# A change to a kernel

A Trainium2 kernel in raw Bass. Each change is traced through the code before it is run; then its result is given, and at the end why.

## The inputs

From the reference program:

~~~python
D_MODEL = 1024
BATCH = 1
SEQ = 256
DEPTH = 1
HEAD_DIM = 64
MOBA_HEADS = 8
MOBA_BLOCK = 256
MOBA_TOPK = 3
MOBA_Q_CHUNK = 16
SWA_Q_HEADS = 8
SWA_KV_HEADS = 2
SWA_WINDOW = 128
MEM_LEN = 256
XATTN_HEADS = 4
XATTN_HEAD_DIM = 128
N_GROUPS = 4
EXPERTS_PER_GROUP = 8
EXPERT_TOPK = 2
D_EXPERT = 256
RMS_EPS = 1e-6
NEG = -1e30
MOBA_WIDTH = MOBA_HEADS * HEAD_DIM
SWA_Q_WIDTH = SWA_Q_HEADS * HEAD_DIM
SWA_KV_WIDTH = SWA_KV_HEADS * HEAD_DIM
IN_SPLITS = (MOBA_WIDTH, MOBA_WIDTH, MOBA_WIDTH,
             SWA_Q_WIDTH, SWA_KV_WIDTH, SWA_KV_WIDTH,
             D_MODEL, D_MODEL)
IN_WIDTH = sum(IN_SPLITS)
kernel_name = "hybrid_moba_swa_gated_hiermoe"
_drawn_inputs = setup_inputs
def setup_inputs(seed: int = 0) -> dict:
    key = jax.random.key(seed)
    ks = jax.random.split(key, 24)
    L, D = DEPTH, D_MODEL
    f32 = jnp.float32
    nrm = lambda k, shape, fan_in: jax.random.normal(k, shape, f32) * (fan_in ** -0.5)
    gain = lambda k, shape: 1.0 + 0.02 * jax.random.normal(k, shape, f32)
    return {
        "x": jax.random.normal(ks[0], (BATCH, SEQ, D), f32),
        "mem": jax.random.normal(ks[1], (BATCH, MEM_LEN, D), f32),
        "mix_norm_g": gain(ks[2], (L, D)),
        "w_in": nrm(ks[3], (L, D, IN_WIDTH), D),
        "moba_out_w": nrm(ks[4], (L, MOBA_WIDTH, D), MOBA_WIDTH),
        "swa_out_w": nrm(ks[5], (L, SWA_Q_WIDTH, D), SWA_Q_WIDTH),
        "swa_sinks": 0.5 * jax.random.normal(ks[6], (L, SWA_Q_HEADS), f32),
        "mix_out_w": nrm(ks[7], (L, D, D), D),
        "xattn_norm_g": gain(ks[8], (L, D)),
        "mem_norm_g": gain(ks[9], (L, D)),
        "xattn_wq": nrm(ks[10], (L, D, XATTN_HEADS * XATTN_HEAD_DIM), D),
        "xattn_wkv": nrm(ks[11], (L, D, 2 * XATTN_HEADS * XATTN_HEAD_DIM), D),
        "xattn_wo": nrm(ks[12], (L, XATTN_HEADS * XATTN_HEAD_DIM, D), XATTN_HEADS * XATTN_HEAD_DIM),
        "ffn_norm_g": gain(ks[13], (L, D)),
        "router_group_w": nrm(ks[14], (L, D, N_GROUPS), D),
        "router_group_b": 0.01 * jax.random.normal(ks[15], (L, N_GROUPS), f32),
        "router_expert_w": nrm(ks[16], (L, D, N_GROUPS * EXPERTS_PER_GROUP), D),
        "router_expert_b": 0.01 * jax.random.normal(ks[17], (L, N_GROUPS * EXPERTS_PER_GROUP), f32),
        "expert_w_gate": nrm(ks[18], (L, N_GROUPS, EXPERTS_PER_GROUP, D, D_EXPERT), D),
        "expert_w_up": nrm(ks[19], (L, N_GROUPS, EXPERTS_PER_GROUP, D, D_EXPERT), D),
        "expert_w_down": nrm(ks[20], (L, N_GROUPS, EXPERTS_PER_GROUP, D_EXPERT, D), D_EXPERT),
        "final_norm_g": gain(ks[21], (D,)),
    }
def setup_inputs(seed=0):
    import zlib
    import numpy as np
    out = dict(_drawn_inputs(seed))
    spreads = {}
    factors = {'xattn_norm_g': 8.0,
     'mem_norm_g': 8.0,
     'router_group_b': 200.0,
     'router_expert_b': 42.488,
     'final_norm_g': 20.814,
     'ffn_norm_g': 8.0}
    for name, (base, spread) in spreads.items():
        noise = np.random.default_rng([zlib.crc32(name.encode()), seed]).standard_normal(out[name].shape)
        drawn = base * np.exp(spread * noise) if base else spread * noise
        out[name] = __import__('jax').numpy.asarray(drawn.astype(out[name].dtype))
    for name, factor in factors.items():
        out[name] = (out[name] * factor).astype(out[name].dtype)
    return out
~~~

## The kernel

This version passes the check below. Parts that the changes do not touch are left out, as marked.

~~~python
from contextlib import ExitStack
import concourse.bass as bass
from concourse import mybir
P = 128
def hybrid_layer(nc, x, mem, mix_norm_g, w_in, moba_out_w, swa_out_w, swa_sinks, mix_out_w, xattn_norm_g,
                 mem_norm_g, xattn_wq, xattn_wkv, xattn_wo, ffn_norm_g, router_group_w, router_group_b,
                 router_expert_w, router_expert_b, expert_w_gate, expert_w_up, expert_w_down,
                 final_norm_g, out):
    F32, F32R = mybir.dt.float32, mybir.dt.float32r
    I32, U32 = mybir.dt.int32, mybir.dt.uint32
    ALU, ACT, AX = mybir.AluOpType, mybir.ActivationFunctionType, mybir.AxisListType
    T, D = x.shape[1], x.shape[2]
    TT, KD = T // P, D // P
    HD, HEADS, WINDOW = 64, 8, 128
# ... lines 15 to 17 left out
    NG, EPG = expert_w_gate.shape[1], expert_w_gate.shape[2]
    NE, FE = NG * EPG, expert_w_gate.shape[4]
    KF = FE // P
    WIN = 32
    QE = P // WIN
    QUADS = NE // QE
    ROUNDS = T // WIN
    EPS, NEG, BIG = 1e-6, -1e30, -3e38
    UNLISTED = 1000
    CW = 256
    HK = 4
    SK = T + WINDOW
# ... lines 30 to 61 left out
    GU_CHUNKS, MOE_CHUNKS = KD, KD + KF * 2
    BODY_QUADS = 4
    BODIES, BODY_CHUNKS = QUADS // BODY_QUADS, BODY_QUADS * MOE_CHUNKS
# ... lines 65 to 76 left out
    RUN = 4
# ... lines 78 to 82 left out
    with ctx:
# ... lines 84 to 88 left out
        def sb(name, shape, dt, offset=None):
            n = 4
            for s in shape[1:]:
                n *= s
            offset = region((n + 31) // 32 * 32) if offset is None else offset
            return nc.alloc_sbuf_tensor_at(name, shape, dt, offset=offset)
        slot_at = [region(8192) for _ in range(11)]
# ... lines 96 to 103 left out
        xres = sb("xres", [P, TT, D], F32, xres_at)
        xn_at = region(8192)
        xn = sb("xn", [P, TT, D], F32, xn_at)
        xg = sb("xg", [P, TT, D], F32, xn_at)
# ... lines 108 to 133 left out
        sc_at = region(6144 + 3072)
        scores = sb("scores", [P, 2, 2, SK], F32, sc_at)
        probT = sb("probT", [P, 2, SK], F32, sc_at + 6144)
        g_rows = sb("g_rows", [4 * KD, P], F32, sc_at)
        xprob = sb("xprob", [P, XH, TT, T], F32, sc_at)
        h3T = sb("h3T", [P, KD, T], F32, sc_at)
        ones_r = sb("ones_r", [P, P], F32R, sc_at + 8192)
        below_r = sb("below_r", [P, P], F32R, sc_at + 8192 + 512)
        slot_at += [sc_at, xres_at]
        slots = [sb(f"moe_slot{s}", [P, 2048], F32, a) for s, a in enumerate(slot_at)]
# ... lines 144 to 150 stand in the diff
        silu_g = sb("silu_g", [P, FE], F32, r1 + 15360)
# ... lines 152 to 157 stand in the diff
            n = 4
            for s in shape[1:]:
                n *= s
            rt += (n + 31) // 32 * 32
            assert rt <= w_at + HK * CW * 4
            return nc.alloc_sbuf_tensor_at(name, shape, dt, offset=rt - (n + 31) // 32 * 32)
        logit = small("logit", [P, TT, NE])
        g_log = small("g_log", [P, TT, 8])
        g_top, e_top = small("g_top", [P, TT, 8]), small("e_top", [P, TT, 8])
# ... lines 167 to 178 stand in the diff
        ident = sb("ident", [P, P], F32)
        below = sb("below", [P, P], F32)
        ones = sb("ones", [P, P], F32)
        gains = sb("gains", [P, 4, KD], F32)
        gains_moe = sb("gains_moe", [P, KH, RUN], F32)
        dist_at = region(2 * SK * 4 + KD * (NG + NE) * 4)
        dist = sb("dist", [P, 2, SK], F32, dist_at)
        wr = sb("wr", [P, KD, NG + NE], F32, r3)
        wrg = sb("wrg", [P, KD, NG + NE], F32, dist_at + 2 * SK * 4)
        y_sb = sb("y_sb", [P, D], F32, dist_at)
        br, br_all = sb("br", [1, NG + NE], F32), sb("br_all", [P, NG + NE], F32)
        sink_row = sb("sink_row", [1, HEADS], F32)
# ... lines 191 to 196 stand in the diff
        mhalf = sb("mhalf", [P, TT], F32)
        nmax = sb("nmax", [P, 2, 2, 2], F32)
        rsum, rinv = sb("rsum", [P, 2, 4], F32), sb("rinv", [P, 2, 4], F32)
        sink_arg, sink_exp = sb("sink_arg", [P, 2, 4], F32), sb("sink_exp", [P, 2, 4], F32)
        xmax, xnmax = sb("xmax", [P, XH, TT], F32), sb("xnmax", [P, XH, TT], F32)
# ... lines 202 to 208 stand in the diff
        NT_BANKS3 = (SC[0], SC[1], PT[1], PO[1])
        def sem(name):
            return ctx.enter_context(nc.semaphore(name))
        x_in = [sem(f"x_in{t}") for t in range(TT)]
# ... lines 213 to 216 left out
        c_ident, c_ones, c_misc, c_gain, c_sink_ps, c_sink = (
            sem(n) for n in ("c_ident", "c_ones", "c_misc", "c_gain", "c_sink_ps", "c_sink"))
# ... lines 219 to 221 left out
        sq_done, ms_done, rs_done, xn_done, x0n_done = (
            sem(n) for n in ("sq_done", "ms_done", "rs_done", "xn_done", "x0n_done"))
# ... lines 224 to 233 left out
        h3_act, h3_dve, r_ew, r_weight, r_posm, r_slots, w_step, logits_ps = (
            sem(n) for n in ("h3_act", "h3_dve", "r_ew", "r_weight", "r_posm", "r_slots", "w_step", "logits_ps"))
        r_step, r_top, r_exp, r_mask, pos_ps, trips_set = (
            sem(n) for n in ("r_step", "r_top", "r_exp", "r_mask", "pos_ps", "trips_set"))
        sel_made, gather_ps, moe_x_sb, selT_ps, selT_sb, chunk_used, silu_done, hid_done = (
            sem(n) for n in ("sel_made", "gather_ps", "moe_x_sb", "selT_ps", "selT_sb", "chunk_used",
# ... lines 240 to 243 left out
        xg_done, res_copied = sem("xg_done"), sem("res_copied")
        back_ps = [[sem(f"back_ps{t}{half}") for half in range(2)] for t in range(TT)]
        fin_xg, fin_act, fin_dve, out_done = (sem(n) for n in ("fin_xg", "fin_act", "fin_dve", "out_done"))
        block = ctx.enter_context(nc.Block())
        MEM_NORM, X2_NORM, X3_NORM = 1, 2, 3
        V1 = last["vx"]
        def sq_count(n, t):
            return 2 * n + t + 1 if n in (0, MEM_NORM) else 4 + 4 * (n - X2_NORM) + 3 + t
# ... lines 252 to 260 left out
        def _(sp):
# ... lines 262 to 269 left out
            def load_experts(i, body):
                q, c = divmod(i, MOE_CHUNKS)
                s, e0 = slot_of_chunk(i), (body * BODY_QUADS + q) * QE
                if c < GU_CHUNKS:
                    kh, e = divmod(c, QE)
                    dst = slots[s][:].rearrange("p (j n) -> p j n", j=2)
                    sp.dma_start(dst[:, 0:1], wg_v[kh, :, bass.ds(e0 + e, 1), :]).then_inc(moe_in[s], 16)
                    sp.dma_start(dst[:, 1:2], wu_v[kh, :, bass.ds(e0 + e, 1), :]).then_inc(moe_in[s], 16)
                else:
                    kt, pair = divmod(c - GU_CHUNKS, 2)
                    dst = slots[s][:].rearrange("p (e d) -> p e d", e=2)
# ... lines 281 to 291 left out
            for g in range(NW, NH):
# ... lines 293 to 296 left out
                if prefetched == 8 and g > 2 * at["kx"] + 1:
                    sp.wait_ge(xn_done, 1 + TT)
                    load_experts(8, 0)
                    prefetched = 9
                if g in (2 * V1 + 3, 2 * V1 + 4):
                    sp.wait_ge(half_done, 2 * last["qx"] + 2)
# ... lines 303 to 305 left out
            sp.wait_ge(half_done, 2 * V1 + 2)
            load_experts(11, 0)
            load_experts(12, 0)
            sp.wait_ge(xs_ps, XH)
            load_experts(13, 0)
            sp.wait_ge(xpv_ps, XH)
            load_experts(14, 0)
            sp.wait_ge(lo_done, NH)
            load_experts(15, 0)
            sp.wait_ge(half_done, NH - 1)
            load_experts(16, 0)
            sp.wait_ge(half_done, NH)
            for i in range(17, 20):
                load_experts(i, 0)
            sp.wait_ge(logits_ps, 1)
            load_experts(20, 0)
            sp.wait_ge(xg_done, 2 * TT)
            sp.wait_ge(res_copied, 1)
            load_experts(21, 0)
            for i in range(SLOTS, BODY_CHUNKS):
                sp.wait_ge(chunk_used, previous_user(i) + 1)
                load_experts(i, 0)
            sp.wait_ge(trips_set, 1)
            total = sp.value_load(trips[0:1, 0:1], min_val=BODIES, max_val=BODIES * ROUNDS)
            with sp.Fori(1, total) as body:
# ... lines 331 to 344 stand in the diff
            pool.memset(ident[:], 0.0).then_inc(c_misc, 1)
            pool.memset(mean_sq[:], 0.0)
            pool.memset(ones[:], 1.0).then_inc(c_ones, 1)
            pool.wait_ge(c_misc, 1)
            pool.affine_select(out=ident[:], in_=ident[:], compare_op=ALU.not_equal, fill=1.0, base=0,
                               pattern=[[-1, P]], channel_multiplier=1).then_inc(c_ident, 1)
            pool.memset(mhalf[:], -0.5).then_inc(c_misc, 1)
            for kind in range(2):
                pool.iota(dist[:, kind, 0:P], [[1, P]], base=0, channel_multiplier=-1,
                          allow_small_or_imprecise_dtypes=True).then_inc(c_misc, 1)
                pool.iota(dist[:, kind, P:SK], [[1, T]], base=-P, channel_multiplier=-1,
                          allow_small_or_imprecise_dtypes=True).then_inc(c_misc, 1)
            pool.wait_ge(c_misc, 6)
            for kind in range(2):
                pool.affine_select(out=dist[:, kind, 0:P], in_=dist[:, kind, 0:P], compare_op=ALU.is_ge,
                                   fill=NEG, base=0, pattern=[[-1, P]], channel_multiplier=1).then_inc(c_misc, 1)
                pool.affine_select(out=dist[:, kind, P:SK], in_=dist[:, kind, P:SK], compare_op=ALU.is_ge,
                                   fill=NEG, base=P, pattern=[[-1, T]], channel_multiplier=1).then_inc(c_misc, 1)
            pool.wait_ge(c_misc, 10)
            pool.affine_select(out=dist[:, 1, P:SK], in_=dist[:, 1, P:SK], compare_op=ALU.is_gt, fill=NEG,
                               base=WINDOW - P, pattern=[[1, T]], channel_multiplier=-1).then_inc(c_misc, 1)
# ... lines 366 to 371 stand in the diff
                               pattern=[[1, P]], channel_multiplier=-1).then_inc(c_misc, 1)
            def inverse_root(n):
                for t in range(TT):
                    pool.wait_ge(ms_done, 2 * n + t + 1)
                    pool.tensor_tensor(rnorm[:, n, t:t + 1], mean_eps[:, n, t:t + 1], mhalf[:, 0:1], ALU.pow)\
                        .then_inc(rs_done, 1)
# ... lines 378 to 380 left out
            pool.tensor_tensor(wrg[:], wr[:], gains[:, X3_NORM].unsqueeze(2).broadcast_to([P, KD, NG + NE]),
                               ALU.mult).then_inc(c_misc, 1)
            inverse_root(MEM_NORM)
            for j in range(UNITS):
                pool.wait_ge(s_inv, j + 1)
                for tt in range(TT):
                    cols = slice(0, P) if tt == 0 else slice(P, SK)
                    for hh in range(2):
                        i = 2 * tt + hh
                        pool.tensor_scalar(scores[:, j % 2, hh, cols], scores[:, j % 2, hh, cols],
                                           rinv[:, j % 2, i:i + 1], 1.0, ALU.mult, ALU.mult).then_inc(s_norm, 1)
            inverse_root(X2_NORM)
            for h in range(XH):
                pool.wait_ge(xs_inv, h + 1)
                for tt in range(TT):
                    pool.tensor_scalar(xprob[:, h, tt], xprob[:, h, tt], xinv[:, h, tt:tt + 1], 1.0,
                                       ALU.mult, ALU.mult).then_inc(xs_norm, 1)
            pool.tensor_copy(ones_r[:], ones[:]).then_inc(c_misc, 1)
            pool.tensor_copy(below_r[:], below[:]).then_inc(c_misc, 1)
# ... lines 400 to 416 left out
        def _(act):
# ... lines 418 to 423 left out
            def squares(n, src, t, half, junk=xn):
                cols = slice(half * 512, (half + 1) * 512)
                act.activation(junk[:, t, cols], src, ACT.Square, scale=float(D) ** -0.5,
                               accum_out=mean_sq[:, n, t, half:half + 1]).then_inc(sq_done, 1)
            def whole_squares(n, rows, t):
                act.activation(xn[:, t], rows[:, t], ACT.Square, scale=float(D) ** -0.5,
                               accum_out=mean_sq[:, n, t, 0:1]).then_inc(sq_done, 1)
            def row_squares(n, rows, t, half):
                src = rows[:, t, half * 512:(half + 1) * 512]
                if n == X3_NORM:
                    act.activation(junk3[half][:, t], src, ACT.Square, scale=float(D) ** -0.5,
                                   accum_out=mean_sq[:, n, t, half:half + 1]).then_inc(sq_done, 1)
                else:
                    squares(n, src, t, half)
            def unit_hi(n, hi, u):
                act.wait_ge(nt_ps, 4 * n + u + 1)
                for i in range(2):
                    k = 2 * u + i
                    op = act.activation(hi[:, k], NT_BANKS[u][:, i * T:(i + 1) * T], ACT.Copy,
                                        scale=gains[:, n, k:k + 1])
                op.then_inc(nt_hi, 1)
            def split_hi(g):
# ... lines 446 to 450 left out
                act.activation(w_hi[:, g % NS], w_raw[:, g % NW], ACT.Copy).then_inc(hi_done, 1)
            def evacuate(c):
                k, i, src = kinds[c], kinds[:c].count(kinds[c]), PJ[c % 2]
# ... lines 454 to 459 left out
                elif k == "ka":
                    op = act.activation(ka[:, 2 * i:2 * i + 2], two, ACT.Copy)
                elif k == "va":
                    op = act.activation(va[:, :, i * CW:(i + 1) * CW], two, ACT.Copy)
                elif k == "kvb":
                    for g in range(2):
                        for half in range(2):
                            act.activation(kb2[half * HD:(half + 1) * HD, g], src[g * HD:(g + 1) * HD, 0:T], ACT.Copy)
# ... lines 468 to 474 stand in the diff
                elif k == "qx":
                    op = act.activation(qx[:, 2 * i:2 * i + 2], two, ACT.Copy)
                else:
                    op = act.activation(vx[:, :, i * CW:(i + 1) * CW], two, ACT.Copy)
                op.then_inc(ev_act, 1)
            def exponentials(j):
                b = j % 2
                act.wait_ge(s_max, s_max_count(j))
                for tt in range(TT):
                    cols = slice(0, P) if tt == 0 else slice(P, SK)
# ... lines 485 to 490 left out
            def prob_out(j):
# ... lines 492 to 494 left out
                for hh in range(2):
                    act.activation(probT[:, hh], PT[hh][:, 0:SK], ACT.Copy).then_inc(pt_sb, 1)
            def mix_out_hi(j):
                act.wait_ge(pv_ps, j + 1)
                act.activation(mixT_hi[:, j], PO[j % 2][:, 0:T], ACT.Copy).then_inc(mix_hi, 1)
# ... lines 500 to 502 left out
            act.wait_ge(rs_done, 1)
            act.activation(xn[:, 0], xres[:, 0], ACT.Copy, scale=rnorm[:, 0, 0:1]).then_inc(x0n_done, 1)
# ... lines 505 to 574 left out
            def xexponentials(h):
                act.wait_ge(xs_max, 2 * h + 2)
                for tt in range(TT):
                    act.activation(xprob[:, h, tt], XS_BANKS[h][:, tt * T:(tt + 1) * T], ACT.Exp,
                                   scale=xscale[:, tt:tt + 1], bias=xnmax[:, h, tt:tt + 1],
# ... lines 580 to 587 left out
            def ox_out_hi(h):
                act.wait_ge(xpv_ps, h + 1)
                act.activation(oxT_hi[:, h], PO[h % 2][:, 0:T], ACT.Copy).then_inc(ox_hi, 1)
            for h in range(XH):
                if h % 2 == 0:
# ... lines 593 to 595 left out
                    act.activation(xpT[:, 0], PT[0][:], ACT.Copy).then_inc(xpt_act, 1)
# ... lines 597 to 601 left out
            def h3_out(u):
                act.wait_ge(nt_ps, 4 * X3_NORM + u + 1)
                act.activation(h3T[:, 2 * u:2 * u + 2], NT_BANKS3[u][:].rearrange("p (k q) -> p k q", k=2),
                               ACT.Copy).then_inc(h3_act, 1)
            h3_out(0)
            act.wait_ge(ev_dve, evac_count(NC - 1) - 2)
            for t in range(TT):
                row_squares(X3_NORM, xres, t, 0)
            h3_out(2)
# ... lines 611 to 618 stand in the diff
                        src = xres[:, t, half].rearrange("p (q r) -> p r q", r=RUN)
                        dst = xg[:, t, half].rearrange("p (r q) -> p r q", r=RUN)
                    else:
# ... lines 622 to 634 stand in the diff
            with act.Fori(0, total) as body:
                for q in range(BODY_QUADS):
                    n = body * BODY_QUADS + q
                    act.wait_ge(chunk_used, n * MOE_CHUNKS + GU_CHUNKS)
                    act.activation(silu_g[:], PJ[0][:, 0:FE], ACT.Silu).then_inc(silu_done, 1)
                    act.wait_ge(hidT_ps, n + 1)
                    act.activation(hidT[:], HID_T.rearrange("p (k s) -> p k s", k=KF), ACT.Copy)\
                        .then_inc(hidT_sb, 1)
                    act.wait_ge(y0_ps, n + 1)
                    act.activation(y_sb[:, 0:512], SC[0][:], ACT.Copy).then_inc(y_act, 1)
# ... lines 645 to 655 stand in the diff
            def means(n, t):
                dve.wait_ge(sq_done, sq_count(n, t))
                dve.tensor_scalar(mean_eps[:, n, t:t + 1], mean_sq[:, n, t, 0:1], mean_sq[:, n, t, 1:2], EPS,
                                  ALU.add, ALU.add).then_inc(ms_done, 1)
            def normalise(n, src, tiles=range(TT)):
                for t in range(TT):
                    means(n, t)
                for t in tiles:
                    dve.wait_ge(rs_done, 2 * n + t + 1)
                    dve.tensor_scalar(xn[:, t], src[:, t], rnorm[:, n, t:t + 1], None, ALU.mult).then_inc(xn_done, 1)
# ... lines 666 to 679 left out
            def bias_and_max(j):
# ... lines 681 to 684 left out
                for hh in range(2):
                    h = 2 * (j % PAIRS) + hh
                    dve.scalar_tensor_tensor(out=scores[:, b, hh], in0=dist[:, int(swa)], scalar=2.0 ** -(h + 1),
                                             in1=SC[hh][:, 0:SK], op0=ALU.mult, op1=ALU.add).then_inc(s_bias, 1)
                dve.wait_ge(s_bias, 2 * j + 2)
                for tt in range(TT):
                    cols = slice(0, P) if tt == 0 else slice(P, SK)
# ... lines 692 to 704 left out
            def inverse_sums(j):
                b = j % 2
                dve.wait_ge(s_exp, s_exp_count(j))
                if j >= PAIRS:
                    dve.tensor_tensor(rsum[:, b], rsum[:, b], sink_exp[:, b], ALU.add).then_inc(c_sink, 1)
# ... lines 710 to 718 left out
            dve.tensor_copy(gains[:], PO[0][:, 0:4 * KD].rearrange("p (n k) -> p n k", n=4)).then_inc(c_gain, 1)
# ... lines 720 to 728 left out
            dve.tensor_scalar(nsinks[:], PO[1][:, 0:HEADS], -1.0, None, ALU.mult).then_inc(c_gain, 1)
            dve.tensor_copy(br_all[:], PO[1][:, HEADS:HEADS + NG + NE]).then_inc(c_gain, 1)
            dve.wait_ge(c_sink, 1)
            dve.wait_ge(c_gain, 3)
            for c in range(FIRST_UNDER):
                split_lo(2 * c + 2)
# ... lines 735 to 741 stand in the diff
                    bias_and_max(i)
                split_lo(2 * c + 2)
                if i < UNITS:
                    inverse_sums(i)
# ... lines 746 to 750 left out
            def merged_lo(m):
                dve.wait_ge(mg_hi, m + 1)
                dve.tensor_tensor(mgT_lo[:, 2 * m:2 * m + 2], gates[:, 2 * m:2 * m + 2],
                                  mgT_hi[:, 2 * m:2 * m + 2].bitcast(F32), ALU.subtract).then_inc(mg_lo, 1)
            for m in range(4):
# ... lines 756 to 770 left out
                dve.tensor_tensor(ga, ga, gb, ALU.add).then_inc(mg_sum, 1)
            def add_residual(src, col):
                dst = xres[:, :, col:col + CW]
                dve.tensor_tensor(dst, dst, src[:].rearrange("p (t n) -> p t n", t=TT), ALU.add).then_inc(ev_dve, 1)
# ... lines 775 to 832 left out
            def h3_out(u):
                dve.wait_ge(nt_ps, 4 * X3_NORM + u + 1)
                dve.tensor_copy(h3T[:, 2 * u:2 * u + 2], NT_BANKS3[u][:].rearrange("p (k q) -> p k q", k=2))\
                    .then_inc(h3_dve, 1)
            for m in range(4):
                c, half = at["xo"] + m // 2, m % 2
                dve.wait_ge(half_done, 2 * c + half + 1)
# ... lines 840 to 846 left out
            def mark(ts, op):
                op.then_inc(r_step, 1)
                steps[0] += 1
                for t in ts:
                    done[t] = steps[0]
            def after(ts):
                dve.wait_ge(r_step, max(done[t] for t in ts))
            both_tiles = range(TT)
            mark(both_tiles, dve.memset(g_log[:], BIG))
            after(both_tiles)
            dve.wait_ge(rs_done, 2 * (X3_NORM + 1))
            dve.wait_ge(logits_ps, 1)
            for t in range(TT):
                mark([t], dve.scalar_tensor_tensor(out=g_log[:, t, 0:NG], in0=LOGIT[:, t * 64:t * 64 + NG],
                                                   scalar=rnorm[:, X3_NORM, t:t + 1], in1=br_all[:, 0:NG],
                                                   op0=ALU.mult, op1=ALU.add))
            for t in range(TT):
                after([t])
                mark([t], dve.max(g_top[:, t], g_log[:, t]))
            for t in range(TT):
                dve.scalar_tensor_tensor(out=logit[:, t], in0=LOGIT[:, t * 64 + NG:t * 64 + NG + NE],
                                         scalar=rnorm[:, X3_NORM, t:t + 1], in1=br_all[:, NG:NG + NE],
                                         op0=ALU.mult, op1=ALU.add)
# ... lines 870 to 903 stand in the diff
            after(both_tiles)
# ... lines 905 to 936 stand in the diff
                for q in range(BODY_QUADS):
                    n = body * BODY_QUADS + q
                    experts = bass.ds((body % BODIES) * (BODY_QUADS * QE) + q * QE, QE)
                    for half in range(2):
                        dve.wait_ge(gather_ps, n * 2 + half + 1)
                        dve.tensor_tensor(moe_x[:, half * 4:half * 4 + 4],
                                          SC[half][:].rearrange("p (k s) -> p k s", k=4),
                                          gains_moe[:, half].unsqueeze(2)
                                          .broadcast_to([P, 4, P]), ALU.mult).then_inc(moe_x_sb, 1)
# ... lines 946 to 952 stand in the diff
                    dve.tensor_tensor(hid[:], silu_g[:], PJ[0][:, FE:2 * FE], ALU.mult).then_inc(hid_done, 1)
# ... lines 954 to 960 stand in the diff
            for t in range(TT):
                dve.wait_ge(sq_done, sq_count(X3_NORM, TT - 1) + t + 1)
                dve.tensor_tensor(moe_x[:, 4 * t:4 * t + 4].rearrange("p k s -> p (k s)"), ACC[t][0][:],
                                  fin_g[:, 0:512], ALU.mult).then_inc(fin_xg, 1)
            for t in range(TT):
# ... lines 966 to 972 stand in the diff
            def transpose_unit(banks, src, u, t):
                for i in range(2):
                    k = 2 * u + i
                    op = pe.transpose(banks[u][:, i * T + t * P:i * T + (t + 1) * P], src[:, t, k * P:(k + 1) * P],
                                      ident[:])
# ... lines 978 to 995 left out
            def half_chunk(g, hi, lo, ready=None, before=0, tiles=1):
# ... lines 997 to 1007 left out
                for k in range(HK):
                    if ready is not None and k % tiles == 0:
                        pe.wait_ge(ready, before + (k0 + k) // tiles + 1)
                    for j in range(2):
                        W = (w_hi[:, b, k], w_lo[:, b, k])
                        wcol = [w[:, j * P:(j + 1) * P] for w in W]
                        X = (hi[:, k0 + k], lo[:, k0 + k])
# ... lines 1015 to 1040 left out
            def pair_transposes(j):
# ... lines 1042 to 1044 left out
                for hh in range(2):
                    for i in range(3):
                        cols = slice(i * P, (i + 1) * P)
# ... lines 1048 to 1139 left out
            X = 2 * at["xo"]
# ... lines 1141 to 1161 left out
            logits((6, 7)).then_inc(logits_ps, 1)
            def copy_residual(half):
                for t in range(TT):
                    op = pe.matmul(ACC[t][half][:], ident[:], xres[:, t, half * 512:(half + 1) * 512], start=True,
# ... lines 1166 to 1196 stand in the diff
                                pe.wait_ge(moe_in[slot_of_chunk(i)], landed(i, body))
                        for e in range(QE):
                            s = slot_of_chunk(q * MOE_CHUNKS + kh * QE + e)
                            both_w = slots[s][:].rearrange("p (j r f) -> p r j f", j=2, r=RUN)
                            op = pe.matmul(PJ[0][e * WIN:(e + 1) * WIN, :].rearrange("p (j f) -> p j f", j=2),
                                           moe_x[:, k, e * WIN:(e + 1) * WIN], both_w[:, r],
# ... lines 1203 to 1209 stand in the diff
                    op.then_inc(selT_ps, 1)
                    pe.wait_ge(hid_done, n + 1)
                    for k in range(KF):
                        op = pe.transpose(HID_T[:, k * P:(k + 1) * P], hid[:, k * P:(k + 1) * P], ident[:])
# ... lines 1214 to 1227 left out
                    def back_to_tokens(t, half):
                        pe.matmul(ACC[t][half][:], selwT[:, t * P:(t + 1) * P],
                                  y_sb[:, half * 512:(half + 1) * 512], start=False, stop=True,
                                  skip_group_check=True).then_inc(back_ps[t][half], 1)
# ... lines 1232 to 1238 left out
                    down(1, 1)
                    pe.wait_ge(y_act, n + 1)
                    back_to_tokens(0, 0)
                    back_to_tokens(1, 0)
# ... lines 1243 to 1248 stand in the diff
_OUTS = [((1, 256, 1024), "float32")]
def kernel(**inputs):
    import numpy as _np
    import concourse.bacc as _bacc
# ... lines 1253 to 1267 left out
~~~

## The check

Each version is built for the chip and then run in the instruction-level simulator with its race detector on. The run must end, and the outputs must be finite and agree with the reference within bounds. A version can fail by a data race, a semaphore race, a deadlock, NaN or inf, wrong values, a read of memory that it has not written, or a refusal by the build. The simulator fills memory that was never written with NaN and refuses most reads of bytes that still belong to an earlier tile.

## Change 1, to the kernel above

~~~diff
--- before.py
+++ after.py
@@ -144,7 +144,6 @@
         assert len(slots) == SLOTS
         moe_x = sb("moe_x", [P, KD, P], F32, r1 + 8192)
         sel = sb("sel", [P, TT, QE, WIN], F32, r1 + 12288)
-        sel_norm = sb("sel_norm", [P, TT, QE, WIN], F32, sc_at + 8192)
         selw = sb("selw", [P, TT, QE, WIN], F32, r1 + 13312)
         junk3 = [sb(f"junk3{half}", [P, TT, 512], F32, r1 + (8192, 12288)[1 - half]) for half in range(2)]
         selwT = sb("selwT", [P, T], F32, r1 + 14336)
@@ -152,6 +151,7 @@
         hid = sb("hid", [P, FE], F32, r2 + 16384)
         hidT = sb("hidT", [P, KF, P], F32, r2 + 17408)
         fin_g = sb("fin_g", [P, D], F32, slot_at[8])
+        fin_rows = sb("fin_rows", [P, TT, D], F32, slot_at[0])
         rt = w_at
         def small(name, shape, dt=F32):
             nonlocal rt
@@ -167,12 +167,11 @@
         g_idx, e_idx = small("g_idx", [P, TT, 8], U32), small("e_idx", [P, TT, 8], U32)
         g_idf, e_idf = small("g_idf", [P, TT, 8]), small("e_idf", [P, TT, 8])
         g_exp, g_sum, g_neg = small("g_exp", [P, TT, 4]), small("g_sum", [P, TT]), small("g_neg", [P, TT])
-        pen, e_log = small("pen", [P, TT, NG]), small("e_log", [P, TT, NG, EPG])
+        other, e_log = small("other", [P, TT, NG]), small("e_log", [P, TT, NG, EPG])
         e_neg, e2 = small("e_neg", [P, TT]), small("e2", [P, TT])
         den, ew = small("den", [P, TT]), small("ew", [P, 2, TT])
-        first, both = small("first", [P, TT, NE]), small("both", [P, TT, NE], F32R)
+        picked, both = small("picked", [P, TT, 2, NE]), small("both", [P, TT, NE], F32R)
         wfirst, wboth = small("wfirst", [P, TT, NE]), small("wboth", [P, TT, NE])
-        slot_of = small("slot_of", [P, TT, NE])
         posm = small("posm", [P, TT, NE])
         cmax, over, nover = small("cmax", [P, 1]), small("over", [P, 8]), small("nover", [P, 1])
         trips = small("trips", [P, 1], I32)
@@ -191,6 +190,7 @@
         sinks, nsinks = sb("sinks", [P, HEADS], F32), sb("nsinks", [P, HEADS], F32)
         iota_e = sb("iota_e", [P, NE], F32)
         iota_rw = sb("iota_rw", [P, ROUNDS], F32)
+        iota_place = sb("iota_place", [P, WIN], F32)
         mean_sq = sb("mean_sq", [P, 4 + 1, TT, 2], F32)
         mean_eps, rnorm = (sb(n, [P, 4 + 1, TT], F32) for n in ("mean_eps", "rnorm"))
         xscale = sb("xscale", [P, TT], F32)
@@ -202,7 +202,7 @@
         xsum, xinv = sb("xsum", [P, XH, TT], F32), sb("xinv", [P, XH, TT], F32)
         PJ, SC, PT, PO = ([ctx.enter_context(nc.psum_tensor(f"{n}{i}", [P, 512], F32)) for i in range(2)]
                           for n in ("proj", "score", "probt", "attno"))
-        LOGIT, LISTED, COUNTS = SC[0], SC[1], SC[0]
+        LOGIT, LISTED, COUNTS = SC[0], SC[1], PT[0]
         ACC = ((PO[0], PJ[1]), (PO[1], PT[1]))
         HID_T, SEL_T = PT[0][:, 0:KF * P], SC[1][:, 0:T]
         NT_BANKS = (PT[0], PT[1], SC[0], SC[1])
@@ -331,14 +331,14 @@
                 for i in range(BODY_CHUNKS):
                     sp.wait_ge(chunk_used, body * BODY_CHUNKS + previous_user(i) + 1)
                     load_experts(i, body % BODIES)
-            sp.wait_ge(sel_made, total * (3 * BODY_QUADS))
+            sp.wait_ge(sel_made, total * (2 * BODY_QUADS))
             sp.dma_start(fin_g[:], final_norm_g.rearrange("(a n) -> a n", a=1).broadcast_to([P, D]))\
                 .then_inc(fin_in, 16)
             for t in range(TT):
                 for half, scaled in ((1, fin_dve), (0, fin_act)):
                     cols = slice(half * 512, (half + 1) * 512)
                     sp.wait_ge(scaled, t + 1)
-                    sp.dma_start(out[0, t * P:(t + 1) * P, cols], xg[:, t, cols]).then_inc(out_done, 16)
+                    sp.dma_start(out[0, t * P:(t + 1) * P, cols], fin_rows[:, t, cols]).then_inc(out_done, 16)
             sp.wait_ge(out_done, 16 * 2 * TT)
         @block.gpsimd
         def _(pool):
@@ -366,6 +366,8 @@
             pool.iota(iota_e[:], [[1, NE]], base=0, channel_multiplier=0,
                       allow_small_or_imprecise_dtypes=True).then_inc(c_misc, 1)
             pool.iota(iota_rw[:], [[WIN, ROUNDS]], base=UNLISTED, channel_multiplier=0,
+                      allow_small_or_imprecise_dtypes=True).then_inc(c_misc, 1)
+            pool.iota(iota_place[:], [[1, WIN]], base=UNLISTED, channel_multiplier=0,
                       allow_small_or_imprecise_dtypes=True).then_inc(c_misc, 1)
             pool.wait_ge(c_ones, 1)
             pool.affine_select(out=below[:], in_=ones[:], compare_op=ALU.is_gt, fill=0.0, base=0,
@@ -468,7 +470,7 @@
                     op = act.activation(vb[:], src[:, T:2 * T].rearrange("p (t d) -> p t d", t=TT), ACT.Copy)
                 elif k == "gate":
                     if i == 0:
-                        act.wait_ge(c_misc, 15)
+                        act.wait_ge(c_misc, 16)
                     op = act.activation(gates[:, 2 * i:2 * i + 2], two, ACT.Copy)
                 elif k == "kx":
                     op = act.activation(kx[:, 2 * i:2 * i + 2], two, ACT.Copy)
@@ -611,8 +613,8 @@
             act.wait_ge(ev_dve, evac_count(NC - 1))
             for t in range(TT):
                 row_squares(X3_NORM, xres, t, 1)
-            act.wait_ge(sq_done, sq_count(X3_NORM, TT - 1))
-            for t in range(TT):
+            for t in range(TT):
+                act.wait_ge(rs_done, 2 * X3_NORM + t + 1)
                 for h in range(2):
                     half = slice(h * (D // 2), (h + 1) * (D // 2))
                     if KH == 2:
@@ -622,13 +624,12 @@
                         runs = slice(h * (RUN // 2), (h + 1) * (RUN // 2))
                         src = xres[:, t].rearrange("p (q r) -> p r q", r=RUN)[:, runs]
                         dst = xg[:, t].rearrange("p (r q) -> p r q", r=RUN)[:, runs]
-                    act.activation(dst, src, ACT.Copy).then_inc(xg_done, 1)
-            for t in range(TT):
-                act.wait_ge(r_top, t + 1)
+                    act.activation(dst, src, ACT.Copy, scale=rnorm[:, X3_NORM, t:t + 1]).then_inc(xg_done, 1)
+            act.wait_ge(r_top, 2)
+            for t in range(TT):
                 act.activation(g_exp[:, t], g_log[:, t, 0:NG], ACT.Exp, bias=g_neg[:, t:t + 1],
                                accum_out=g_sum[:, t:t + 1]).then_inc(r_exp, 1)
             for t in range(TT):
-                act.wait_ge(r_top, TT + t + 1)
                 act.activation(e2[:, t:t + 1], e_top[:, t, 1:2], ACT.Exp, bias=e_neg[:, t:t + 1]).then_inc(r_exp, 1)
             act.wait_ge(trips_set, 1)
             total = act.value_load(trips[0:1, 0:1], min_val=BODIES, max_val=BODIES * ROUNDS)
@@ -645,11 +646,11 @@
             for half in range(2):
                 for t in range(TT):
                     act.wait_ge(back_ps[t][half], total * BODY_QUADS)
-                    squares(4, ACC[t][half][:], t, half, xg)
+                    squares(4, ACC[t][half][:], t, half, fin_rows)
             for t in range(TT):
                 act.wait_ge(fin_xg, t + 1)
                 act.wait_ge(rs_done, 2 * 4 + t + 1)
-                act.activation(xg[:, t, 0:512], moe_x[:, 4 * t:4 * t + 4].rearrange("p k s -> p (k s)"), ACT.Copy,
+                act.activation(fin_rows[:, t, 0:512], moe_x[:, 4 * t:4 * t + 4].rearrange("p k s -> p (k s)"), ACT.Copy,
                                scale=rnorm[:, 4, t:t + 1]).then_inc(fin_act, 1)
         @block.vector
         def _(dve):
@@ -735,7 +736,7 @@
                 split_lo(2 * c + 3)
                 if c == 1:
                     normalise(MEM_NORM, mem_raw)
-            dve.wait_ge(c_misc, 15)
+            dve.wait_ge(c_misc, 16)
             for i in range(STEPS):
                 c = FIRST_UNDER + i
                 if i < UNITS:
@@ -870,34 +871,53 @@
             for t in range(TT):
                 after([t])
                 mark([t], dve.max_index(g_idx[:, t], g_top[:, t], g_log[:, t]))
-            for t in range(TT):
-                dve.tensor_scalar(g_neg[:, t:t + 1], g_top[:, t, 0:1], -1.0, None, ALU.mult).then_inc(r_top, 1)
             after(both_tiles)
             mark(both_tiles, dve.tensor_copy(g_idf[:], g_idx[:]))
             after(both_tiles)
-            for t in range(TT):
-                mark(both_tiles, dve.tensor_scalar(pen[:, t], iota_e[:, 0:NG], g_idf[:, t, 0:1], BIG,
-                                                   ALU.not_equal, ALU.mult))
+            mark(both_tiles, dve.tensor_tensor(other[:], iota_e[:, 0:NG].unsqueeze(1).broadcast_to([P, TT, NG]),
+                                               g_idf[:, :, 0:1].broadcast_to([P, TT, NG]), ALU.not_equal))
             after(both_tiles)
-            mark(both_tiles, dve.tensor_tensor(e_log[:], logit[:].rearrange("p t (g e) -> p t g e", g=NG),
-                                               pen[:].unsqueeze(3).broadcast_to([P, TT, NG, EPG]), ALU.add))
-            after(both_tiles)
-            for t in range(TT):
+            for t in range(TT):
+                mark([t], dve.scalar_tensor_tensor(out=e_log[:, t],
+                                                   in0=other[:, t].unsqueeze(2).broadcast_to([P, NG, EPG]), scalar=BIG,
+                                                   in1=logit[:, t].rearrange("p (g e) -> p g e", g=NG),
+                                                   op0=ALU.mult, op1=ALU.add))
+            for t in range(TT):
+                after([t])
                 mark([t], dve.max(e_top[:, t], e_log[:, t].rearrange("p g e -> p (g e)")))
             for t in range(TT):
                 after([t])
                 mark([t], dve.max_index(e_idx[:, t], e_top[:, t], e_log[:, t].rearrange("p g e -> p (g e)")))
-            for t in range(TT):
-                dve.tensor_scalar(e_neg[:, t:t + 1], e_top[:, t, 0:1], -1.0, None, ALU.mult).then_inc(r_top, 1)
             after(both_tiles)
             mark(both_tiles, dve.tensor_copy(e_idf[:], e_idx[:]))
             after(both_tiles)
-            for t in range(TT):
-                mark([t], dve.tensor_scalar(first[:, t], iota_e[:], e_idf[:, t, 0:1], None, ALU.is_equal))
-            for t in range(TT):
-                after([t])
-                dve.scalar_tensor_tensor(out=both[:, t], in0=iota_e[:], scalar=e_idf[:, t, 1:2], in1=first[:, t],
-                                         op0=ALU.is_equal, op1=ALU.add).then_inc(r_mask, 1)
+            mark(both_tiles, dve.tensor_tensor(
+                picked[:], iota_e[:].unsqueeze(1).unsqueeze(1).broadcast_to([P, TT, 2, NE]),
+                e_idf[:, :, 0:2].unsqueeze(3).broadcast_to([P, TT, 2, NE]), ALU.is_equal))
+            after(both_tiles)
+            dve.tensor_tensor(both[:], picked[:, :, 0], picked[:, :, 1], ALU.add).then_inc(r_mask, 1)
+            dve.tensor_scalar(g_neg[:], g_top[:, :, 0], -1.0, None, ALU.mult).then_inc(r_top, 1)
+            dve.tensor_scalar(e_neg[:], e_top[:, :, 0], -1.0, None, ALU.mult).then_inc(r_top, 1)
+            dve.wait_ge(r_mask, 1)
+            dve.wait_ge(pos_ps, 1)
+            dve.scalar_tensor_tensor(out=posm[:], in0=LISTED[:, 0:TT * NE].rearrange("p (t e) -> p t e", t=TT),
+                                     scalar=float(UNLISTED), in1=both[:].bitcast(F32), op0=ALU.add, op1=ALU.mult)\
+                .then_inc(r_posm, 1)
+            dve.wait_ge(r_posm, 1)
+            iota_s = iota_place[:].unsqueeze(1).unsqueeze(1).broadcast_to([P, TT, QE, WIN])
+            def one_hots(experts):
+                dve.tensor_tensor(sel[:], posm[:, :, experts].unsqueeze(3).broadcast_to([P, TT, QE, WIN]),
+                                  iota_s, ALU.is_equal).then_inc(sel_made, 1)
+            one_hots(slice(0, QE))
+            dve.wait_ge(pos_ps, 2)
+            mark(both_tiles, dve.tensor_reduce(cmax[:], COUNTS[:, 0:NE], axis=AX.X, op=ALU.max))
+            after(both_tiles)
+            mark(both_tiles, dve.tensor_scalar(over[:, 0:ROUNDS - 1], iota_rw[:, 1:ROUNDS], cmax[:], float(UNLISTED),
+                                               ALU.subtract, ALU.is_lt))
+            after(both_tiles)
+            mark(both_tiles, dve.tensor_reduce(nover[:], over[:, 0:ROUNDS - 1], axis=AX.X, op=ALU.add))
+            after(both_tiles)
+            dve.tensor_scalar(trips[:], nover[:], float(BODIES), float(BODIES), ALU.mult, ALU.add).then_inc(trips_set, 1)
             dve.wait_ge(r_exp, 2 * TT)
             mark(both_tiles, dve.scalar_tensor_tensor(out=den[:], in0=e2[:], scalar=1.0, in1=g_sum[:], op0=ALU.add,
                                                       op1=ALU.mult))
@@ -905,32 +925,8 @@
             mark(both_tiles, dve.reciprocal(ew[:, 0], den[:]))
             after(both_tiles)
             dve.tensor_tensor(ew[:, 1], ew[:, 0], e2[:], ALU.mult).then_inc(r_ew, 1)
-            dve.wait_ge(pos_ps, 1)
-            dve.scalar_tensor_tensor(out=posm[:], in0=LISTED[:, 0:TT * NE].rearrange("p (t e) -> p t e", t=TT),
-                                     scalar=float(UNLISTED), in1=both[:].bitcast(F32), op0=ALU.add, op1=ALU.mult)\
-                .then_inc(r_posm, 1)
-            dve.wait_ge(pos_ps, 2)
-            mark(both_tiles, dve.tensor_reduce(cmax[:], COUNTS[:, 0:NE], axis=AX.X, op=ALU.max))
-            dve.wait_ge(r_posm, 1)
-            dve.tensor_scalar(slot_of[:], posm[:], -float(UNLISTED), None, ALU.add).then_inc(r_slots, 1)
-            after(both_tiles)
-            mark(both_tiles, dve.tensor_scalar(over[:, 0:ROUNDS - 1], iota_rw[:, 1:ROUNDS], cmax[:], float(UNLISTED),
-                                               ALU.subtract, ALU.is_lt))
-            after(both_tiles)
-            mark(both_tiles, dve.tensor_reduce(nover[:], over[:, 0:ROUNDS - 1], axis=AX.X, op=ALU.add))
-            after(both_tiles)
-            dve.tensor_scalar(trips[:], nover[:], float(BODIES), float(BODIES), ALU.mult, ALU.add).then_inc(trips_set, 1)
-            dve.wait_ge(r_slots, 1)
-            rnorm_bc = rnorm[:, X3_NORM].unsqueeze(2).unsqueeze(3).broadcast_to([P, TT, QE, WIN])
-            iota_s = iota_e[:, 0:WIN].unsqueeze(1).unsqueeze(1).broadcast_to([P, TT, QE, WIN])
             dve.wait_ge(c_gain, 3)
-            def one_hots(experts, made):
-                dve.tensor_tensor(sel[:], slot_of[:, :, experts].unsqueeze(3).broadcast_to([P, TT, QE, WIN]),
-                                  iota_s, ALU.is_equal).then_inc(sel_made, 1)
-                dve.wait_ge(sel_made, made + 1)
-                dve.tensor_tensor(sel_norm[:], sel[:], rnorm_bc, ALU.mult).then_inc(sel_made, 1)
             dve.wait_ge(gm_in, 16)
-            one_hots(slice(0, QE), 0)
             dve.wait_ge(trips_set, 1)
             total = dve.value_load(trips[0:1, 0:1], min_val=BODIES, max_val=BODIES * ROUNDS)
             with dve.Fori(0, total) as body:
@@ -946,7 +942,7 @@
                     dve.wait_ge(r_weight, TT)
                     dve.tensor_tensor(selw[:], sel[:], wboth[:, :, experts].unsqueeze(3)
                                       .broadcast_to([P, TT, QE, WIN]), ALU.mult).then_inc(sel_made, 1)
-                    dve.tensor_scalar(slot_of[:, :, experts], slot_of[:, :, experts], -float(WIN), None, ALU.add)\
+                    dve.tensor_scalar(posm[:, :, experts], posm[:, :, experts], -float(WIN), None, ALU.add)\
                         .then_inc(slots_moved, 1)
                     dve.wait_ge(slots_moved, n + 1)
                     dve.wait_ge(silu_done, n + 1)
@@ -954,7 +950,7 @@
                     dve.wait_ge(selT_ps, n + 1)
                     dve.tensor_copy(selwT[:], SEL_T).then_inc(selT_sb, 1)
                     next_body = (body + (q + 1) // BODY_QUADS) % BODIES
-                    one_hots(bass.ds(next_body * (BODY_QUADS * QE) + (q + 1) % BODY_QUADS * QE, QE), n * 3 + 3)
+                    one_hots(bass.ds(next_body * (BODY_QUADS * QE) + (q + 1) % BODY_QUADS * QE, QE))
                     dve.wait_ge(chunk_used, n * MOE_CHUNKS + MOE_CHUNKS)
                     dve.tensor_copy(y_sb[:, 512:], SC[1][:]).then_inc(y_dve, 1)
             dve.wait_ge(fin_in, 16)
@@ -966,7 +962,7 @@
                 means(4, t)
             for t in range(TT):
                 dve.wait_ge(rs_done, 2 * 4 + t + 1)
-                dve.scalar_tensor_tensor(out=xg[:, t, 512:], in0=ACC[t][1][:], scalar=rnorm[:, 4, t:t + 1],
+                dve.scalar_tensor_tensor(out=fin_rows[:, t, 512:], in0=ACC[t][1][:], scalar=rnorm[:, 4, t:t + 1],
                                          in1=fin_g[:, 512:], op0=ALU.mult, op1=ALU.mult).then_inc(fin_dve, 1)
         @block.tensor
         def _(pe):
@@ -1166,31 +1162,38 @@
                                    stop=True)
                 return op
             copy_residual(0)
-            copy_residual(1).then_inc(res_copied, 1)
-            pe.wait_ge(c_misc, 17)
-            pe.wait_ge(r_mask, 2)
+            pe.wait_ge(c_misc, 18)
+            pe.wait_ge(r_mask, 1)
             flat = both[:].rearrange("p t e -> p (t e)")
             pe.matmul(LISTED[:, 0:2 * NE], below_r[:], flat, start=True, stop=False, skip_group_check=True)
             pe.matmul(LISTED[:, NE:2 * NE], ones_r[:], both[:, 0], start=False, stop=True, skip_group_check=True)\
                 .then_inc(pos_ps, 1)
             pe.matmul(COUNTS[:, 0:NE], ones_r[:], both[:, 0], start=True, stop=False)
             pe.matmul(COUNTS[:, 0:NE], ones_r[:], both[:, 1], start=False, stop=True).then_inc(pos_ps, 1)
+            def copy_residual_tile(t, half):
+                return pe.matmul(ACC[t][half][:], ident[:], xres[:, t, half * 512:(half + 1) * 512], start=True,
+                                 stop=True)
+            copy_residual_tile(0, 1)
+            def gather(half):
+                for k in range(half * 4, half * 4 + 4):
+                    for t in range(TT):
+                        op = pe.matmul(SC[half][:, (k % 4) * P:(k % 4 + 1) * P], xg[:, t, k * P:(k + 1) * P],
+                                       sel[:, t].rearrange("p e s -> p (e s)"), start=t == 0, stop=t == TT - 1)
+                op.then_inc(gather_ps, 1)
             pe.wait_ge(xg_done, 2 * TT)
+            pe.wait_ge(sel_made, 1)
+            gather(0)
+            copy_residual_tile(1, 1).then_inc(res_copied, 1)
             pe.wait_ge(trips_set, 1)
             total = pe.value_load(trips[0:1, 0:1], min_val=BODIES, max_val=BODIES * ROUNDS)
             with pe.Fori(0, total) as body:
                 for q in range(BODY_QUADS):
                     n = body * BODY_QUADS + q
-                    pe.wait_ge(sel_made, n * 3 + 2)
-                    for k in range(KD):
-                        for t in range(TT):
-                            op = pe.matmul(SC[k // 4][:, (k % 4) * P:(k % 4 + 1) * P], xg[:, t, k * P:(k + 1) * P],
-                                           sel_norm[:, t].rearrange("p e s -> p (e s)"), start=t == 0, stop=t == TT - 1)
-                        if k % 4 == 3:
-                            op.then_inc(gather_ps, 1)
                     for k in range(KD):
                         kh, r = divmod(k, RUN)
                         if r == 0:
+                            if kh == 1:
+                                gather(1)
                             pe.wait_ge(moe_x_sb, n * 2 + kh + 1)
                             for e in range(QE):
                                 i = q * MOE_CHUNKS + kh * QE + e
@@ -1203,7 +1206,7 @@
                                            start=k == 0, stop=k == KD - 1)
                             if r == RUN - 1:
                                 op.then_inc(chunk_used, 1)
-                    pe.wait_ge(sel_made, n * 3 + 3)
+                    pe.wait_ge(sel_made, n * 2 + 2)
                     for t in range(TT):
                         op = pe.transpose(SEL_T[:, t * P:(t + 1) * P], selw[:, t].rearrange("p e s -> p (e s)"),
                                           ident[:])
@@ -1243,6 +1246,8 @@
                     pe.wait_ge(y_dve, n + 1)
                     for t in range(TT):
                         back_to_tokens(t, 1)
+                    pe.wait_ge(sel_made, n * 2 + 3)
+                    gather(0)
 _INS = ["x", "mem", "mix_norm_g", "w_in", "moba_out_w", "swa_out_w", "swa_sinks", "mix_out_w", "xattn_norm_g",
         "mem_norm_g", "xattn_wq", "xattn_wkv", "xattn_wo", "ffn_norm_g", "router_group_w", "router_group_b",
         "router_expert_w", "router_expert_b", "expert_w_gate", "expert_w_up", "expert_w_down", "final_norm_g"]
~~~

### Trace

1. The diff, hunk by hunk.
 - `sel_norm` at `sc_at + 8192` goes. `fin_rows` [P, TT, D] (8192 bytes) is added at `slot_at[0]`.
 - Small region: `pen` becomes `other`, `first` becomes `picked` [P, TT, 2, NE], and `slot_of` goes.
 - `iota_place` [P, 32] is added. `COUNTS` moves from SC[0] to PT[0].
 - SP: the final wait on `sel_made` uses 2 per quad, and the output DMAs read `fin_rows`.
 - Pool: one more iota on `c_misc`; the ACT and DVE waits go 15 to 16, the PE wait 17 to 18.
 - ACT: `xg` is scaled by rnorm, `r_top` is waited once for 2, and the final squares and rows go to `fin_rows`.
 - DVE: router rewritten, `one_hots` made early, `posm` decremented in the loop.
 - PE: `gather` is split into halves, with half 0 issued before the loop and at the end of each quad. `copy_residual(1)` is split by tile.

2. Space. TT=2, NE=32. The small region drops `first` (256) and `slot_of` (256) and adds `picked` (512); `other` keeps the size of `pen`. The sum is unchanged. `iota_place` adds 128 bytes per partition through `region`; the total cannot be formed, since lines 84 to 88 are left out.

3. `c_misc`. Pool's increments: ident memset 1, mhalf 2, four iotas 6, four selects 10, one select 11, `iota_e` 12, `iota_rw` 13, `iota_place` 14, `below` 15, `wrg` 16, `ones_r` 17, `below_r` 18. The old counts were 15 after `wrg` and 17 after `below_r`, so 16 and 18 match. `iota_place` also precedes the DVE `c_misc` wait for 16. Semaphore increments from the eight Q7 cores join per instruction, and 18 is the full total.

4. Router on DVE. `other` = (iota != group index), read by `scalar_tensor_tensor` as other*BIG + logit; for the chosen group 0*BIG + logit = logit, else about -3e38, finite. Who orders `logit`? Its writes at `dve.scalar_tensor_tensor(out=logit[:, t]` carry no increment. In the old code, too, several marked instructions intervened. After them come the `max_index` marks, `tensor_copy`, and `other`, each awaited by `after`. DVE instructions complete in queue order, so a later completion being awaited covers it; several DVE instructions intervene, the Trainium skill's remedy for a stale same-engine read.
 `e_log[:, t]` in0 is [P, NG, EPG] broadcast, in1 the same shape; both are SBUF starting at partition 0. `after([t])` follows. Legal.

5. `picked[:]` is [P, 2, 2, 32]; in0 iota_e is broadcast over two axes, in1 `e_idf[:, :, 0:2]` over the last. That is partition plus three free dims. Can `tensor_tensor` hold it? The Trainium skill mentions `s3s3d3_tt` for three 3-D patterns. The passing `one_hots` used [P, TT, QE, WIN] with `slot_of[:, :, experts].unsqueeze(3)` under `tensor_tensor`: strides NE, 1, 0, and iota 0, 0, 1. Those also carry three free dims, and neither operand collapses further than the new ones. `e_idf` strides are 8, 1, 0. Same form, accepted.

6. `both` = sum of the two masks, F32R output, `r_mask` 1; the PE waits for 1. A tensor_tensor output at F32R: the old form was a scalar_tensor_tensor into the same tile. `both[:]` is one instruction covering both tiles, so one increment suffices. `g_neg[:]` [P, 2] from `g_top[:, :, 0]` [P, 2] stride 8 matches. `r_top` reaches 2 after both; ACT waits for 2 before both exponentials. `e_top`, `g_top` were awaited by `after`.
 Does ACT read `g_log` safely? It is complete by then. `r_exp` totals 4, and DVE waits for `2 * TT` = 4.

7. `posm`: LISTED is SC[1], PE writes [0:64] then `pos_ps` 1. DVE waits on 1. posm = (count + 1000)*both: for a listed expert 1000+rank, else 0. `iota_place` counts 1000..1031, so equality picks ranks 0..31 in round 0. Each visit subtracts 32; ranks 32..63 match next. An unlisted entry starts at 0 and falls, never reaching 1000. Old: slot_of = posm - 1000. The values agree.

8. `wboth` is computed by someone else, between lines 400 and 416 on Pool, which is left out. Does Pool read `posm` or `slot_of`? The name `slot_of` does not appear in printed Pool lines. `r_slots` is no longer incremented; a wait in the left-out lines would hang, yet the only printed wait on it was DVE's and it is removed. Pool's weights need `r_ew` and `e_idf`; `first` no longer exists, so a left-out line naming it would raise NameError. The declarations `wfirst`, `wboth`, `r_weight` are all there. Lines 400 to 416 are declared untouched by the change, so what they read is unseen, and the verdict cannot rest on it. `wfirst` could be built from `iota_e`, `e_idf` and `ew` directly.

9. COUNTS on PT[0], `start=True`. Who used PT[0] last? `NT_BANKS3` is SC[0], SC[1], PT[1], PO[1]; PT[0] was last read by DVE's last xo residual add, before the router in the dependency chain (xo, h3, logits). The next writer is HID_T in the loop, after `hid_done` of quad 0; DVE read COUNTS into `cmax` earlier on its own queue and awaited it. Closed.
 SC[0] held LOGIT, which the early `gather(0)` overwrites. LOGIT reads by DVE precede `sel_made` 1. SC[1] held LISTED; its read into posm precedes `one_hots`. Gather(1) into SC[1] waits inside the loop behind `moe_x_sb`? Order: for kh=0 no gather; at kh=1 `gather(1)` is issued before its wait. Quad 0: LISTED was read before `sel_made` 1, closed.

10. SC[1] across the quad. SEL_T is SC[1][0:256], and DVE copies SC[1] to `y_sb[:, 512:]`, `y_dve`. In quad n, gather(1) follows `moe_x_sb >= n*2+1`. Before it the previous quad ended with `pe.wait_ge(y_dve, n + 1)`, so SC[1] is free. Then SEL_T overwrites SC[1]: gather(1) was read by DVE into moe_x half 1, and PE waited `moe_x_sb >= n*2+2` at kh=1. Closed.
 SC[0]: ACT copies it to `y_sb[:, 0:512]` with `y_act`; PE waits `y_act >= n+1` before `back_to_tokens(0, 0)`, ahead of `gather(0)`. Closed. For `down`, SC[0] is written after gather 0's read (`moe_x_sb`). Closed.

11. `sel` reuse. Counts per quad: one_hots(0) gives 1; quad n: `selw` gives 2n+2, the next `one_hots` 2n+3. PE waits 2n+2 before transposing selw and 2n+3 before gather(0). gather(1) of quad n reads the same `sel` made at 2n+1, and runs before DVE's rewrite: the rewrite follows `selT_ps >= n+1`, whose transposes follow gather(1) on PE in program order. Closed. DVE's `selw` reads `sel` after waits on `gather_ps` n*2+2, and PE issues those gathers after the `sel_made` 2n+1 of that `sel`. For quad 0, the same `gather_ps` waits cover it, since PE issues gather(0) after `sel_made` 1.
 DVE's own loop: `selw` multiplies after `gather_ps` 2n+2, which needs PE to pass `moe_x_sb` 2n+1? PE issues gather(1) after the kh=0 matmuls, which need moe_x_sb 2n+1, which DVE issues after gather_ps 2n+1. No cycle.

12. `posm` decrement: `slots_moved` is waited at n+1 before the next one_hots. WAR against the previous one_hots is covered by DVE's `gather_ps` wait, since PE issues gather(0) after that one_hots' `sel_made`. After the last quad, the extra one_hots uses body modulo, in range. SP waits `sel_made >= total*8`; the final value is total*8+1, so the wait is met once the last `selw` is made, with the last one_hots possibly pending. What does SP guard? It loads `fin_g` at `slot_at[8]`.

13. `fin_g` versus slot 8. Slot 8's final reads: the last body uses chunks with slot indices; the old wait, `3*BODY_QUADS*total`, was met at the last `selw`? Old counts: one_hots gives 2, then quad n: selw 3n+3, one_hots 3n+5; 3N is the selw of the last quad. The new 2N is also selw of the last quad. Same event.

14. `fin_rows` at `slot_at[0]`, 8192 bytes, exactly slot 0. Writers: ACT squares after `back_ps[t][half] >= total*4`, the last PE matmuls, so all PE reads of slot 0 by `chunk_used` are finished. Outstanding DMA into slot 0? SP loads chunks in the body for `sp.Fori(1, total)`, each for a body that PE consumes, with PE waiting `moe_in`; none past the last body. Closed. The squares junk covers both halves of `fin_rows`, then ACT writes half 0 and DVE half 1; DVE's write waits on rs_done, which follows sq_done of the t. `means(4, t)` needs `sq_count(4, t)` = 4+8+3+t = 15+t, covering halves 0 and then half 1 of t in the ACT order. Closed. Is `xg` at all needed there? No.

15. `xg` scaled by rnorm: ACT waits `rs_done >= 2*3+t+1`. Pool's inverse_root(X3_NORM) runs on DVE's `ms_done`; where DVE runs means(X3) lies in 840 to 846, left out, yet the DVE's own `rs_done` wait of 2*(X3_NORM+1) = 8 is printed before the logits, so it is met without the router. `xg` shares bytes with xn (`xn_at`); X3 squares go to `junk3`, and this was written after `sq_done` before. rs_done at t=0 means tile 0's squares done, while ACT itself queued tile 1's before. `xg[:, 0]` does not touch xres. Closed. PE waits `xg_done` 4. rnorm multiplies every row, replacing `sel_norm`: sum over tokens of xg*rnorm*sel is the same.

16. Where does `xres` get overwritten? Slot 12 (`xres_at`) is chunk 21's or another's destination; SP waits `xg_done` 4 and `res_copied` 1 before `load_experts(21, 0)`. Old `copy_residual(1)` came before; new `res_copied` sits on tile (1,1), the last of four copies on PE, in order after (0,1). All reads done. But is it deadlock-prone? PE reaches it after `sel_made` 1 and gather(0), needing DVE, ACT and Pool but not `load_experts(21, 0)`. The 13th slot is loaded later than before, but PE needs it only inside the loop. Closed.

17. ACC banks. ACC[0][1]=PJ[1], ACC[1][1]=PT[1]; copies for half 1 move later than LISTED/COUNTS. PT[1] held transposes of `xres`, read into `h3T` earlier. PJ[0] is not involved. PJ[1]'s last reader is the xo residual add, before h3. COUNTS in PT[0] is a different bank. Closed.
 Slot 11 is `sc_at`, 8192 bytes ending at `sc_at + 8192`; `ones_r`, `below_r` follow it and are no longer overlapped by `sel_norm`.

18. `sel` lies at r1+12288, 1024 bytes per partition; it is now written earlier than before. `junk3[0]` sits at r1+12288 and `junk3[1]` at r1+8192, 4096 bytes each. ACT's half-0 junk write is done before `rs_done` 8, which DVE awaited. `moe_x` at r1+8192 is likewise written later. Closed.

19. Gather start flags. `start=t == 0` in SC[half] with columns of one k at a time; each group closes at t=1 before the next k, so a cleared bank bit does not hurt. At the extra `gather(0)` after the last quad PE waits 2N+1, which DVE's last one_hots supplies. It writes SC[0] while nobody reads it; ACT read SC[0] before `y_act`. Final ACC reads are PO and PJ/PT banks. It reads `xg` and `sel`: `xg` is no longer overwritten by final rows, which `fin_rows` serves. `gather_ps` ends at 2N+1; no wait is misled.

20. `moe_x` WAR. DVE writes moe_x half 0 of quad n+1 after `gather_ps >= 2(n+1)+1`, which PE issues after its quad-n matmuls. The final DVE write of `moe_x` from ACC waits on `sq_done`. Half 1 of quad n: gather_ps 2n+2 comes after the kh=0 matmuls. Closed. PE's matmul of `sel` (F32) with `xg` (F32) has the same dtypes as before.

21. Weighing. The riskiest new access is the final speculative `gather(0)` with `xg` and SC[0], closed by `fin_rows` and by `pe.wait_ge(y_act, n + 1)`. The rank arithmetic and the counts agree. What stays open is Pool's left-out lines 400 to 416 and the room for 128 bytes. The forecast is that it passes.

Verdict before the run: it passes the check (chance of passing: 80 in 100).

### Result

The version passed the check.

## Why change 1 passed

A near version failed with a data race:

~~~text
RaceCondition: Single-core race (core 0)
WRITE(xg_57) without proper synchronization with prior op READ(xg_57) which is PE instruction #2436, but this WRITE is only synchronized with PE instructions through #2432.
Prior Instruction I-4746 :  PE Matmult wait:S[sel_made]>=R[PE_tmp_4743] out=[dt.float32@score0_set:[[512, 128], [1, 128]]] in=[dt.float32@sel_109_set:[[256, 128], [1, 128]], dt.float32@xg_57_set:[[2048, 128], [1, 128]]] start_tensor_calc=True stop_tensor_calc=False tile_size=(128, 128) tile_position=(0, 0) 
[cut]
~~~

From that version to this one:

~~~diff
--- before.py
+++ after.py
@@ -152,4 +152,5 @@
         hidT = sb("hidT", [P, KF, P], F32, r2 + 17408)
         fin_g = sb("fin_g", [P, D], F32, slot_at[8])
+        fin_rows = sb("fin_rows", [P, TT, D], F32, slot_at[0])
         rt = w_at
         def small(name, shape, dt=F32):
@@ -338,5 +339,5 @@
                     cols = slice(half * 512, (half + 1) * 512)
                     sp.wait_ge(scaled, t + 1)
-                    sp.dma_start(out[0, t * P:(t + 1) * P, cols], xg[:, t, cols]).then_inc(out_done, 16)
+                    sp.dma_start(out[0, t * P:(t + 1) * P, cols], fin_rows[:, t, cols]).then_inc(out_done, 16)
             sp.wait_ge(out_done, 16 * 2 * TT)
         @block.gpsimd
@@ -646,9 +647,9 @@
                 for t in range(TT):
                     act.wait_ge(back_ps[t][half], total * BODY_QUADS)
-                    squares(4, ACC[t][half][:], t, half, xg)
+                    squares(4, ACC[t][half][:], t, half, fin_rows)
             for t in range(TT):
                 act.wait_ge(fin_xg, t + 1)
                 act.wait_ge(rs_done, 2 * 4 + t + 1)
-                act.activation(xg[:, t, 0:512], moe_x[:, 4 * t:4 * t + 4].rearrange("p k s -> p (k s)"), ACT.Copy,
+                act.activation(fin_rows[:, t, 0:512], moe_x[:, 4 * t:4 * t + 4].rearrange("p k s -> p (k s)"), ACT.Copy,
                                scale=rnorm[:, 4, t:t + 1]).then_inc(fin_act, 1)
         @block.vector
@@ -962,5 +963,5 @@
             for t in range(TT):
                 dve.wait_ge(rs_done, 2 * 4 + t + 1)
-                dve.scalar_tensor_tensor(out=xg[:, t, 512:], in0=ACC[t][1][:], scalar=rnorm[:, 4, t:t + 1],
+                dve.scalar_tensor_tensor(out=fin_rows[:, t, 512:], in0=ACC[t][1][:], scalar=rnorm[:, 4, t:t + 1],
                                          in1=fin_g[:, 512:], op0=ALU.mult, op1=ALU.mult).then_inc(fin_dve, 1)
         @block.tensor
~~~

The easiest place to break is the `gather(0)` that ends each quad. After the last quad it still runs, reads `xg` columns 0 to 511, and feeds no consumer; no printed wait covers its completion. ACT starts its final squares after `act.wait_ge(back_ps[t][half], total * BODY_QUADS)`, and those increments come from matmuls issued before that gather.

In the near version `squares(4, ACC[t][half][:], t, half, xg)` wrote its junk output into `xg`. The message names an xg write ordered with PE only through #2432, against a PE read at #2436 into `score0` carrying the `sel_made` wait. Counting from the code, if #2432 is `back_to_tokens(0, 0)`, then `(1, 0)`, `(0, 1)` and `(1, 1)` are the next three and the gather's first matmul is the fourth. The writer is likely the square of tile 0, half 0; the message does not name its engine.

Here those writes go to `fin_rows` at `slot_at[0]`. PE's reads of that slot precede `back_to_tokens`, and the Trainium skill states that matmuls complete in program order. The rule of the failure comes from the message: an overwrite needs an ordering with the earlier read. The late gather's product is unused, so wrong output on a chip is doubtful (not run).

The trace in hindsight. The forecast was right. Step 19 decided it: the extra `gather(0)` reads `xg`, which the final rows no longer overwrite. Step 14 is false in one phrase: "the last PE matmuls" is said of those that raise `back_ps`. After them come the eight matmuls of `gather(0)`, four `k` by two `t`, and the near version's race arose there. Its conclusion for slot 0 stands, because the gather reads only `xg` and `sel`. Steps 8, 9 and 15 lean partly on left-out lines, and step 5 on likeness to the passing `one_hots`. The result settles the open doubts for the build and simulator: Pool's left-out lines and the 128 bytes of `iota_place`. Steps 16 and 17 number two slots wrongly. The preload runs through `load_experts(21, 0)` before `for i in range(SLOTS, BODY_CHUNKS)`, which points to 22 slots, and `sc_at` and `xres_at` are appended last, so they are slots 20 and 21, not 11 and 12; the conclusions there do not rest on the numbers. The other recounted numbers hold, among them `c_misc` 18, `sel_made` total*8+1 and `sq_count` 15+t.

To carry over. When a prefetch is moved to a loop's end, its extra last trip still reads its buffers; check that code after the loop does not overwrite them on a wait raised by matmuls issued before that prefetch.
